# Interleaves two fp32 tensors element by element along the last dimension

A Trainium2 kernel in Tile, and a series of changes to it. Each change is traced through the code, then its result is given.

The inputs are read as `n` = 8 flat tiles of 128 partitions by 8192 columns, held in two alternating buffers each, `xt[b]` and `yt[b]`. The sync queue issues nearly all loads, the vector engine copies x into the even and y into the odd columns of `ot[0]` and `ot[1]`, half a tile at a time, and the scalar queue stores each woven half. `xsem`, `hsem` and `ysem` count landed loads, `woven` counts finished copies (four per tile), and `osem[h]` counts finished stores from `ot[h]`. A small early DMA into `os_[0]` is ordered before the real stores by `tsem`. At the end all semaphores are returned to zero, by `sem_clear` on the scalar queue and by a sync `nop` for `osem[1]`.

## The reference

~~~python
import numpy as np
def setup_inputs():
    batch, seq, dim = 32, 256, 1024
    return {
        "x": np.random.randn(batch, seq, dim).astype(np.float32),
        "y": np.random.randn(batch, seq, dim).astype(np.float32),
    }
def reference(x: np.ndarray, y: np.ndarray) -> np.ndarray:
    batch, seq, dim = x.shape
    result = np.zeros((batch, seq, dim * 2), dtype=np.float32)
    result[..., 0::2] = x
    result[..., 1::2] = y
    return result.astype(np.float32)
import numpy as _np_drawn
_drawn = setup_inputs
def setup_inputs():
    _np_drawn.random.seed(255864058)
    return _drawn()
~~~

## The kernel

This version passes the check below.

~~~python
import concourse.bass as bass
import concourse.tile as tile
from concourse import mybir
def _interleave(nc, x, y, out):
    P = 128
    W = 8192
    H = W // 2
    total = 1
    for s in x.shape:
        total *= s
    n = total // (P * W)
    assert n * P * W == total
    def rows(ap, names, k):
        flat = ap.rearrange("b s d -> (b s d)")
        return flat[k * names : (k + 1) * names].rearrange("(p w) -> p w", p=P)
    fp32 = mybir.dt.float32
    xt = [nc.alloc_sbuf_tensor(f"xt{b}", [P, W], fp32).ap() for b in (0, 1)]
    yt = [nc.alloc_sbuf_tensor(f"yt{b}", [P, W], fp32).ap() for b in (0, 1)]
    ot = [nc.alloc_sbuf_tensor(f"ot{b}", [P, W], fp32).ap() for b in (0, 1)]
    xsem = [nc.alloc_semaphore(f"xsem{b}") for b in (0, 1)]
    hsem = nc.alloc_semaphore("hsem")
    tsem = nc.alloc_semaphore("tsem")
    ysem = [nc.alloc_semaphore(f"ysem{b}") for b in (0, 1)]
    woven = nc.alloc_semaphore("woven")
    osem = [nc.alloc_semaphore(f"osem{b}") for b in (0, 1)]
    xs = [rows(x, P * W, k) for k in range(n)]
    ys = [rows(y, P * W, k) for k in range(n)]
    os_ = [rows(out, 2 * P * W, k) for k in range(n)]
    nc.sync.dma_start(out=xt[0][:, :H], in_=xs[0][:, :H]).then_inc(xsem[0], 16)
    few = (slice(0, P, P // 16), slice(0, 128))
    nc.scalar.dma_start(out=os_[0][few], in_=xs[0][few]).then_inc(tsem, 16)
    nc.scalar.dma_start(out=xt[0][:, H:], in_=xs[0][:, H:]).then_inc(hsem, 16)
    for k in range(n):
        b = k % 2
        if k >= 2:
            nc.sync.wait_ge(woven, 4 * (k - 2) + 3)
        if k:
            nc.sync.dma_start(out=xt[b], in_=xs[k]).then_inc(xsem[b], 16)
        if k >= 2:
            nc.sync.wait_ge(woven, 4 * (k - 2) + 4)
        nc.sync.dma_start(out=yt[b], in_=ys[k]).then_inc(ysem[b], 16)
    for k in range(n):
        b = k % 2
        for h in (0, 1):
            c = slice(h * H, (h + 1) * H)
            if h == 0:
                nc.vector.wait_ge(xsem[b], 16 * (k // 2 + 1))
            elif k == 0:
                nc.vector.wait_ge(hsem, 16)
            if k:
                nc.vector.wait_ge(osem[h], 16 * k)
            nc.vector.tensor_copy(out=ot[h][:, 0::2], in_=xt[b][:, c]).then_inc(woven, 1)
            if h == 0:
                nc.vector.wait_ge(ysem[b], 16 * (k // 2 + 1))
            nc.vector.tensor_copy(out=ot[h][:, 1::2], in_=yt[b][:, c]).then_inc(woven, 1)
    nc.scalar.wait_ge(tsem, 16)
    for k in range(n):
        for h in (0, 1):
            nc.scalar.wait_ge(woven, 4 * k + 2 * h + 2)
            nc.scalar.dma_start(
                out=os_[k][:, h * W : (h + 1) * W], in_=ot[h]
            ).then_inc(osem[h], 16)
    nc.scalar.wait_ge(osem[0], 16 * n)
    used = sorted(s.num for s in [*xsem, hsem, tsem, *ysem, woven, osem[0]])
    assert used == list(range(used[0], used[-1] + 1)), used
    nc.scalar.sem_clear(range(used[0], used[-1] + 1))
    nc.sync.nop(nofuse=True).wait_op(osem[1], 16 * n, "sem-ge").then_inc(
        osem[1], -16 * n
    )
def kernel_body(tc, x, y, out):
    nc = tc.nc
    tc.close()
    tc.compile()
    _interleave(nc, x, y, out)
    blocks = nc.main_func.blocks
    for engine in (mybir.EngineType.SP, mybir.EngineType.Activation):
        opening = blocks[0].instructions
        at, moved = next(
            (b, i)
            for b in blocks[1:]
            for i in b.instructions
            if i.engine == engine and i.opcode == "DMACopy"
        )
        assert not (moved.sync_info and moved.sync_info.on_wait)
        body = at.instructions
        body.remove(moved)
        gate = next(
            n
            for n, i in enumerate(opening)
            if i.engine == engine and i.opcode == "Drain"
        )
        opening.insert(gate, moved)
        at.instructions = body
        blocks[0].instructions = opening
_INS = ['x', 'y']
_OUTS = [((32, 256, 2048), 'float32')]
def kernel(**inputs):
    import numpy as _np
    import concourse.bacc as _bacc
    import concourse.tile as _tile
    from concourse import mybir as _mybir
    from concourse.bass_utils import run_bass_kernel_spmd as _run
    nc = _bacc.Bacc("TRN2", target_bir_lowering=False, num_devices=1)
    arrays, args = {}, []
    for name in _INS:
        a = _np.ascontiguousarray(inputs[name])
        if a.dtype.kind in "iu":
            a = a.astype(_np.int64)
        arrays[f"in_{name}_dram"] = a
        args.append(nc.dram_tensor(f"in_{name}_dram", a.shape, _mybir.dt.from_np(a.dtype), kind="ExternalInput").ap())
    for i, (shape, dtype) in enumerate(_OUTS):
        dt = _mybir.dt.from_np(_np.dtype(dtype))
        args.append(nc.dram_tensor(f"out_{i}_dram", shape, dt, kind="ExternalOutput").ap())
    with _tile.TileContext(nc) as tc:
        kernel_body(tc, *args)
    r = _run(nc, [arrays], core_ids=[0])
    got = tuple(r.results[0][f"out_{i}_dram"] for i in range(len(_OUTS)))
    return got[0]
~~~

## The check

Each version is built for the chip and then run in the instruction-level simulator with its race detector on. The run must end, and the outputs must be finite and agree with the reference within bounds. A version can fail by a data race (a PSUM bank conflict among them), a semaphore race, a deadlock, NaN or inf, wrong values, a read of memory that it has not written, or a refusal by the build. The simulator fills memory that was never written with NaN and refuses most reads of bytes that still belong to an earlier tile. Tile gives a tile its slot at its first write; tiles of one tag take their slots in the order in which the code first writes them, while other ready work may be reordered; a deadlock over slots is found when the kernel is built.

## Change 1, to the kernel above

~~~diff
--- before.py
+++ after.py
@@ -19,26 +19,28 @@
     ot = [nc.alloc_sbuf_tensor(f"ot{b}", [P, W], fp32).ap() for b in (0, 1)]
     xsem = [nc.alloc_semaphore(f"xsem{b}") for b in (0, 1)]
     hsem = nc.alloc_semaphore("hsem")
-    tsem = nc.alloc_semaphore("tsem")
     ysem = [nc.alloc_semaphore(f"ysem{b}") for b in (0, 1)]
+    osem = [nc.alloc_semaphore(f"osem{b}") for b in (0, 1)]
     woven = nc.alloc_semaphore("woven")
-    osem = [nc.alloc_semaphore(f"osem{b}") for b in (0, 1)]
     xs = [rows(x, P * W, k) for k in range(n)]
     ys = [rows(y, P * W, k) for k in range(n)]
     os_ = [rows(out, 2 * P * W, k) for k in range(n)]
+    Q = W // 4
+    def parts(k, h):
+        return [slice(0, W)] if k or h else [slice(0, Q), slice(Q, W)]
+    def stored(k, h):
+        return 16 * sum(len(parts(j, h)) for j in range(k))
     nc.sync.dma_start(out=xt[0][:, :H], in_=xs[0][:, :H]).then_inc(xsem[0], 16)
-    few = (slice(0, P, P // 16), slice(0, 128))
-    nc.scalar.dma_start(out=os_[0][few], in_=xs[0][few]).then_inc(tsem, 16)
     nc.scalar.dma_start(out=xt[0][:, H:], in_=xs[0][:, H:]).then_inc(hsem, 16)
     for k in range(n):
         b = k % 2
         if k >= 2:
-            nc.sync.wait_ge(woven, 4 * (k - 2) + 3)
+            nc.scalar.wait_ge(woven, 4 * (k - 2) + 3)
         if k:
-            nc.sync.dma_start(out=xt[b], in_=xs[k]).then_inc(xsem[b], 16)
+            nc.scalar.dma_start(out=xt[b], in_=xs[k]).then_inc(xsem[b], 16)
         if k >= 2:
-            nc.sync.wait_ge(woven, 4 * (k - 2) + 4)
-        nc.sync.dma_start(out=yt[b], in_=ys[k]).then_inc(ysem[b], 16)
+            nc.scalar.wait_ge(woven, 4 * (k - 2) + 4)
+        nc.scalar.dma_start(out=yt[b], in_=ys[k]).then_inc(ysem[b], 16)
     for k in range(n):
         b = k % 2
         for h in (0, 1):
@@ -48,24 +50,25 @@
             elif k == 0:
                 nc.vector.wait_ge(hsem, 16)
             if k:
-                nc.vector.wait_ge(osem[h], 16 * k)
+                nc.vector.wait_ge(osem[h], stored(k, h))
             nc.vector.tensor_copy(out=ot[h][:, 0::2], in_=xt[b][:, c]).then_inc(woven, 1)
             if h == 0:
                 nc.vector.wait_ge(ysem[b], 16 * (k // 2 + 1))
             nc.vector.tensor_copy(out=ot[h][:, 1::2], in_=yt[b][:, c]).then_inc(woven, 1)
-    nc.scalar.wait_ge(tsem, 16)
     for k in range(n):
         for h in (0, 1):
-            nc.scalar.wait_ge(woven, 4 * k + 2 * h + 2)
-            nc.scalar.dma_start(
-                out=os_[k][:, h * W : (h + 1) * W], in_=ot[h]
-            ).then_inc(osem[h], 16)
-    nc.scalar.wait_ge(osem[0], 16 * n)
-    used = sorted(s.num for s in [*xsem, hsem, tsem, *ysem, woven, osem[0]])
+            nc.sync.wait_ge(woven, 4 * k + 2 * h + 2)
+            for c in parts(k, h):
+                nc.sync.dma_start(
+                    out=os_[k][:, h * W : (h + 1) * W][:, c], in_=ot[h][:, c]
+                ).then_inc(osem[h], 16)
+    nc.scalar.wait_ge(osem[0], stored(n, 0))
+    used = sorted(s.num for s in [*xsem, hsem, *ysem, osem[0]])
     assert used == list(range(used[0], used[-1] + 1)), used
     nc.scalar.sem_clear(range(used[0], used[-1] + 1))
-    nc.sync.nop(nofuse=True).wait_op(osem[1], 16 * n, "sem-ge").then_inc(
-        osem[1], -16 * n
+    nc.sync.nop(nofuse=True).then_inc(woven, -4 * n)
+    nc.sync.nop(nofuse=True).wait_op(osem[1], stored(n, 1), "sem-ge").then_inc(
+        osem[1], -stored(n, 1)
     )
 def kernel_body(tc, x, y, out):
     nc = tc.nc
~~~

The loads move to the scalar queue and the stores to the sync queue, `tsem` and its small DMA go, the first store splits in two, and `woven` is reset by a sync `nop`. Two things are to be checked: whether every wait on `woven` has passed before `-4 * n` lands, and whether `stored(k, h)` equals the full `osem[h]` count of all earlier stores from `ot[h]`.

The vector engine raises `woven` 4 * 8 = 32 times. On sync, the `nop` that adds `-4 * n` follows every store in program order, and the last store waits for `4 * 7 + 2 + 2` = 32. So all 32 increments have landed and sync has no wait on `woven` left. The highest scalar wait is `4 * (k - 2) + 4` = 24 at `k` = 7, in front of the last load of `yt[1]`. The copies of tile 7 need that load through `ysem[1]` at 64, so `woven` cannot be 32 until scalar has passed 24. Subtracting 32 leaves zero with nobody waiting. No load waits on a store in its own queue, because stores now sit on sync.

`parts(0, 0)` has two slices and every other call has one. `stored(k, 0)` is thus 16 * (k + 1) for k of 1 or more, and `stored(k, 1)` is 16k, which is 16 for each earlier store from that buffer. The Trainium skill's page "DMA: Bandwidth & Descriptors" says that only the full increment means that all data landed. At `k` = 1 the wait for 32 needs both pieces complete. The totals 144 and 128 follow the same sum.

Verdict: it passes the check.

Result: the version passed the check.

## Change 2, to the kernel above

~~~diff
--- before.py
+++ after.py
@@ -33,12 +33,12 @@
     for k in range(n):
         b = k % 2
         if k >= 2:
-            nc.sync.wait_ge(woven, 4 * (k - 2) + 3)
+            nc.scalar.wait_ge(woven, 4 * (k - 2) + 3)
         if k:
-            nc.sync.dma_start(out=xt[b], in_=xs[k]).then_inc(xsem[b], 16)
+            nc.scalar.dma_start(out=xt[b], in_=xs[k]).then_inc(xsem[b], 16)
         if k >= 2:
-            nc.sync.wait_ge(woven, 4 * (k - 2) + 4)
-        nc.sync.dma_start(out=yt[b], in_=ys[k]).then_inc(ysem[b], 16)
+            nc.scalar.wait_ge(woven, 4 * (k - 2) + 4)
+        nc.scalar.dma_start(out=yt[b], in_=ys[k]).then_inc(ysem[b], 16)
     for k in range(n):
         b = k % 2
         for h in (0, 1):
~~~

The waits and loads of the main load loop move from the sync queue to the scalar queue, which also issues the stores, in a later loop. Two things are to be checked: whether each `woven` count awaited by a scalar load can be reached without a store queued behind it, and whether the `tsem` wait still precedes the first tile store into `os_[0]`.

The scalar queue now holds, in program order, the two opening DMAs, the whole load loop, the `tsem` wait and only then the stores. The loads for `k` = 0 and 1 have no wait. At `k` = 2 scalar waits for `woven` at 3 and then 4. The vector engine supplies these, because the four copies of tile 0 need no store. At `k` = 3 scalar waits for 4 * 1 + 3 = 7.

Counts 5 to 7 come from tile 1. Its first copy into `ot[0]` stands behind `nc.vector.wait_ge(osem[h], 16 * k)`, that is, `osem[0]` at 16. Only the store of tile 0 from `ot[0]` can raise `osem[0]` from 0, and that store is behind the load loop on scalar. So scalar holds at `woven` 4 against 7, the vector engine holds at `osem[0]` 0 against 16, and each needs the other to move first.

`nc.scalar.wait_ge(tsem, 16)` still stands before the store loop, so the small DMA into `os_[0]` is ordered ahead of the first tile store. Scalar never reaches that line. Sync, whose closing `nop` needs `osem[1]` at 128, stays parked too, and the kernel cannot end.

Verdict: it deadlocks.

Result: the version deadlocked.

~~~text
DeadlockException: Deadlock detected!
simulate(): machine quiescent with 7 timeline(s) still parked — deadlock:
  Core 0: ACT waits for DVE, DVE waits for ACT.
  Core 0: ACT is stuck at I-94 (DMACopy, kernel.py:38): woven (Sem106) is 4 and must be >= 7. DVE I-122 (TensorCopy, kernel.py:52) would add 1, but DVE is stuck at it; 27 more instructions would add to it.
  Core 0: DVE is stuck at I-122 (TensorCopy, kernel.py:52): osem0 (Sem107) is 0 and must be >= 16. ACT I-178 (DMACopy, kernel.py:60) would add 16, but comes 11 instructions after I-94, where ACT is stuck; 7 more instructions would add to it.
  Core 0: SP is stuck at I-211 (EventSemaphore): osem1 (Sem108) is 0 and must be >= 128. ACT I-180 (DMACopy, kernel.py:60) would add 16, but comes 12 instructions after I-94, where ACT is stuck; 7 more instructions would add to it.
~~~

## Change 3, to the kernel above

~~~diff
--- before.py
+++ after.py
@@ -17,28 +17,39 @@
     xt = [nc.alloc_sbuf_tensor(f"xt{b}", [P, W], fp32).ap() for b in (0, 1)]
     yt = [nc.alloc_sbuf_tensor(f"yt{b}", [P, W], fp32).ap() for b in (0, 1)]
     ot = [nc.alloc_sbuf_tensor(f"ot{b}", [P, W], fp32).ap() for b in (0, 1)]
+    osem = [nc.alloc_semaphore(f"osem{b}") for b in (1, 0)][::-1]
     xsem = [nc.alloc_semaphore(f"xsem{b}") for b in (0, 1)]
     hsem = nc.alloc_semaphore("hsem")
-    tsem = nc.alloc_semaphore("tsem")
+    gsem = nc.alloc_semaphore("gsem")
     ysem = [nc.alloc_semaphore(f"ysem{b}") for b in (0, 1)]
     woven = nc.alloc_semaphore("woven")
-    osem = [nc.alloc_semaphore(f"osem{b}") for b in (0, 1)]
     xs = [rows(x, P * W, k) for k in range(n)]
     ys = [rows(y, P * W, k) for k in range(n)]
     os_ = [rows(out, 2 * P * W, k) for k in range(n)]
-    nc.sync.dma_start(out=xt[0][:, :H], in_=xs[0][:, :H]).then_inc(xsem[0], 16)
-    few = (slice(0, P, P // 16), slice(0, 128))
-    nc.scalar.dma_start(out=os_[0][few], in_=xs[0][few]).then_inc(tsem, 16)
-    nc.scalar.dma_start(out=xt[0][:, H:], in_=xs[0][:, H:]).then_inc(hsem, 16)
+    def woven_in(k, h):
+        if k == n - 1:
+            return (xt if h == 0 else yt)[(k + 1) % 2]
+        return ot[h]
+    lo, hi = slice(0, H), slice(H, W)
+    nc.sync.dma_start(out=xt[0][:, lo], in_=xs[0][:, lo]).then_inc(xsem[0], 16)
+    nc.scalar.dma_start(out=xt[0][:, hi], in_=xs[0][:, hi]).then_inc(hsem, 16)
+    nc.sync.dma_start(out=yt[0][:, lo], in_=ys[0][:, lo]).then_inc(ysem[0], 16)
+    nc.scalar.dma_start(out=yt[0][:, hi], in_=ys[0][:, hi]).then_inc(gsem, 16)
+    nc.sync.dma_start(out=xt[1], in_=xs[1]).then_inc(xsem[1], 16)
+    nc.scalar.dma_start(out=yt[1], in_=ys[1]).then_inc(ysem[1], 16)
     for k in range(n):
         b = k % 2
-        if k >= 2:
-            nc.sync.wait_ge(woven, 4 * (k - 2) + 3)
-        if k:
-            nc.sync.dma_start(out=xt[b], in_=xs[k]).then_inc(xsem[b], 16)
-        if k >= 2:
-            nc.sync.wait_ge(woven, 4 * (k - 2) + 4)
-        nc.sync.dma_start(out=yt[b], in_=ys[k]).then_inc(ysem[b], 16)
+        for h, (eng, t, src, sem) in enumerate(
+            ((nc.sync, xt, xs, xsem), (nc.scalar, yt, ys, ysem))
+        ):
+            eng.wait_ge(woven, 4 * k + 2 * h + 2)
+            eng.dma_start(
+                out=os_[k][:, h * W : (h + 1) * W], in_=woven_in(k, h)
+            ).then_inc(osem[h], 16)
+            if k + 2 < n:
+                if h == 0:
+                    eng.wait_ge(woven, 4 * k + 3)
+                eng.dma_start(out=t[b], in_=src[k + 2]).then_inc(sem[b], 16)
     for k in range(n):
         b = k % 2
         for h in (0, 1):
@@ -47,21 +58,19 @@
                 nc.vector.wait_ge(xsem[b], 16 * (k // 2 + 1))
             elif k == 0:
                 nc.vector.wait_ge(hsem, 16)
-            if k:
+            if 0 < k < n - 1:
                 nc.vector.wait_ge(osem[h], 16 * k)
-            nc.vector.tensor_copy(out=ot[h][:, 0::2], in_=xt[b][:, c]).then_inc(woven, 1)
+            if k == n - 1 and h == 0:
+                nc.vector.wait_ge(woven, 4 * k)
+            dst = woven_in(k, h)
+            nc.vector.tensor_copy(out=dst[:, 0::2], in_=xt[b][:, c]).then_inc(woven, 1)
             if h == 0:
                 nc.vector.wait_ge(ysem[b], 16 * (k // 2 + 1))
-            nc.vector.tensor_copy(out=ot[h][:, 1::2], in_=yt[b][:, c]).then_inc(woven, 1)
-    nc.scalar.wait_ge(tsem, 16)
-    for k in range(n):
-        for h in (0, 1):
-            nc.scalar.wait_ge(woven, 4 * k + 2 * h + 2)
-            nc.scalar.dma_start(
-                out=os_[k][:, h * W : (h + 1) * W], in_=ot[h]
-            ).then_inc(osem[h], 16)
+            elif k == 0:
+                nc.vector.wait_ge(gsem, 16)
+            nc.vector.tensor_copy(out=dst[:, 1::2], in_=yt[b][:, c]).then_inc(woven, 1)
     nc.scalar.wait_ge(osem[0], 16 * n)
-    used = sorted(s.num for s in [*xsem, hsem, tsem, *ysem, woven, osem[0]])
+    used = sorted(s.num for s in [*xsem, hsem, gsem, *ysem, woven, osem[0]])
     assert used == list(range(used[0], used[-1] + 1)), used
     nc.scalar.sem_clear(range(used[0], used[-1] + 1))
     nc.sync.nop(nofuse=True).wait_op(osem[1], 16 * n, "sem-ge").then_inc(
~~~

Loads and stores are shared between the sync and scalar queues, `tsem` gives way to `gsem`, and the last tile is woven into idle `xt` and `yt` buffers. Two things are to be checked: whether all reads of `xt[0]` and `yt[0]` have ended before `woven_in` has them overwritten, and whether each `k + 2` load waits for the last copy reading `xt[b]` or `yt[b]`.

For `k` = 7, `woven_in` returns `xt[0]` at `h` = 0 and `yt[0]` at `h` = 1, while tile 7 itself lies in `xt[1]` and `yt[1]`. Tile 6 was the last in the `[0]` buffers; its copies are increments 25 to 28 of `woven`, with 25 and 27 reading `xt[0]` and 26 and 28 reading `yt[0]`. Before its first write the vector engine executes `nc.vector.wait_ge(woven, 4 * k)`, which is 28. All four reads have completed by then, and the wait also precedes the `yt[0]` writes. No load refills these buffers after tile 6, because `k + 2 < n` ends at `k` = 5, whose loads go to `xt[1]` and `yt[1]`.

Tile k's last read of `xt[b]` is its third copy and its last read of `yt[b]` is its fourth. Sync waits for `4 * k + 3` before loading `xt[b]`. Scalar's wait is `4 * k + 2 * h + 2` with `h` = 1, which is 4k + 4, before loading `yt[b]`. Each reload follows the last reader.

Neither queue blocks the vector engine: the store from `ot[0]` needs only 4k + 2 and the store from `ot[1]` only 4k + 4. `gsem` at 16 covers the second half of `yt[0]`.

Verdict: it passes the check.

Result: the version passed the check.
